# Modulated two-layer network: windowed attention, short convolution, gated feed-forward blocks

A Trainium2 kernel in Tile, and a series of changes to it. Each change is traced through the code, then its result is given.

The kernel normalises and modulates the input, runs windowed attention with a sink, and then runs a gated convolutional feed-forward block, a short-convolution mixer and a second feed-forward block. Most weight matmuls split both operands into a high and a low float32r part and sum three products in PSUM. The strings `START` and `HEADS` are unrolled into calls; those of `HEADS` interleave projections, scores, values and normalisation with `ada_step`, which accumulates modulation vectors into `aacc` tiles. Scores leave PSUM through a vector minimum and a scalar exponential, and the probabilities are transposed on the PE and multiplied with `V` into the bank `po`. Tile derives the semaphores from the reads and writes of each tile, and tiles of one tag share a fixed number of slots.

## The inputs

The reference program's inputs, by name, type and shape:

~~~text
x: float32 [1, 512, 1024]
c: float32 [1, 1024]
ctx: float32 [1, 256, 1024]
c_ctx: float32 [1024]
ada_w: float32 [2, 1024, 6144]
ada_b: float32 [2, 6144]
norm_mix: float32 [2, 1024]
norm_ffn: float32 [2, 1024]
ffn_w_up: float32 [2, 1024, 5632]
ffn_conv: float32 [2, 3, 5632]
ffn_w_down: float32 [2, 2816, 1024]
win_w_qkv: float32 [1, 1024, 1536]
win_q_norm: float32 [1, 64]
win_k_norm: float32 [1, 64]
win_sink: float32 [1, 16]
win_w_o: float32 [1, 1024, 1024]
sc_w_in: float32 [1, 1024, 3072]
sc_conv: float32 [1, 3, 1024]
sc_w_out: float32 [1, 1024, 1024]
ax_w_qkv: float32 [0, 1024, 1536]
ax_q_norm: float32 [0, 128]
ax_k_norm: float32 [0, 128]
ax_w_o: float32 [0, 1024, 1024]
ml_w_in: float32 [0, 1024, 3088]
ml_b_gate: float32 [0, 16]
ml_h_norm: float32 [0, 256]
ml_w_out: float32 [0, 1024, 1024]
~~~

## The kernel

This version passes the check below.

~~~python
from contextlib import ExitStack
import concourse.bass as bass
import concourse.tile as tile
from concourse import mybir
from concourse._compat import with_exitstack
F32 = mybir.dt.float32
F32R = mybir.dt.float32r
DEP = mybir.DependencyInfo(mybir.DependencyClass.Sync, mybir.DependencyReason.DATA)
AF = mybir.ActivationFunctionType
ALU = mybir.AluOpType
AX = mybir.AxisListType
PSUM = bass.MemoryType.PSUM
P = 128
T = 512
NCTX = 256
D = 1024
KT = D // P
NB = T // P
NH = 16
NKV = 4
HD = 64
DFF = 2816
NF = DFF // P
EPS = 1e-6
NEG = -1e30
LAT_SLOT = (0, 1, 4, 5)
CTX_SLOT = (2, 3)
WIN0 = (0, 0, 1, 2)
WINN = (4, 5, 5, 4)
MASK0 = (5, 2, 2, 0)
HOOK_AT = 6
COLS_AT = (5, 8, 11, 14, 17, 19, 21)
HALF_AT = 2
KEY_BLOCKS = ((0, 2), (0, 3), (0, 4), (0, 4), (1, 4), (2, 4))
PC = {}
_n = 0
for _k, _w in (("c", 16), ("gmix", 16), ("adab", 2 * 6 * KT), ("gffn", 16), ("fconv", 2 * 3 * 2 * NF), ("sconv", 3 * KT),
               ("sink", NH), ("qn", HD), ("qns", HD), ("kn", HD), ("kns", HD)):
    PC[_k] = (_n, _w)
    _n += _w
NPC = _n
NPC0 = PC["gffn"][0]
START = """
    x0 x1 x2 x3 a0 w0 k24 a1 s0 r0 a2 a3 g0 w1 c0 k6 c1 g1 m0 a4 g2 s1 g3 a5 l0 a6 m1 l1 m2 w2 m3 l2 g4 r1 m4 n0 s2 a7 n1 n2 l3 l4
    g5 t0 w3 t1 m5 n3 g6 m6 t2 l5 n4 s3 g7 t3 m7 t4 n5 l6 l7 n6 n7 t5 t6 t7 p0
"""
HEADS = """
    q0 h0 a s0.0 s0.1 s0.3 s0.2 h1 s1.0 s1.1 s1.3 q2 a s1.2 s2.1 s2.3 s2.2 q1 v0.2 q3 v0.0 v0.3 s3.1 a h2 s2.0 a s3.0 s3.2 r0 v0.1 a
    s3.3 v0.4 v0.5 f0 a s4.1 s4.0 s4.3 h3 v1.2 v1.3 a s4.2 s5.1 s5.0 a v1.0 s5.2 v1.1 s5.3 v1.4 v1.5 r1 a s6.0 s6.1 f1 s6.3 h4 a s6.2
    v2.3 a v2.2 s7.0 a A r2 s7.1 s7.3 s7.2 a v2.0 v2.1 v2.4 v2.5 s8.0 f2 a h5 s8.2 v3.3 s8.3 v3.0 s8.1 a s9.0 a s9.1 s9.3 v3.2 v3.1 r3
    a a s9.2 v3.4 s10.0 s10.1 s10.3 v3.5 s10.2 v4.2 f3 h6 v4.3 a v4.1 s11.0 s11.1 s11.3 s11.2 r4 s13.1 v4.0 v4.4 s12.3 a A s12.2 a v4.5
    f4 h7 a v5.3 v5.2 s12.0 s13.0 s12.1 a s13.3 v5.1 a v5.0 s13.2 v5.4 v5.5 r5 f5 s14.0 s14.3 s14.1 s14.2 L v6.2 v6.3 s15.0 W s15.1 r6
    s15.3 s15.2 v6.0 v6.1 v6.4 v6.5 v7.2 v7.3 v7.0 A v7.1 r7 v7.4 f6 v7.5 f7
"""
@with_exitstack
def kernel_body(ctx: ExitStack, tc: tile.TileContext, xT, ctxT, par_d, rope_d, mask_d, ident_d,
                         ada0_d, ada_d, wqkv_d, wo_d, wup_d, wdown_d, wsc_d, wsco_d, out_d):
    nc = tc.nc
    vec, act, pool, pe, sp = nc.vector, nc.scalar, nc.gpsimd, nc.tensor, nc.sync
    cp = ctx.enter_context(tc.tile_pool(name="const", bufs=1))
    wp = ctx.enter_context(tc.tile_pool(name="work", bufs=1))
    rg = ctx.enter_context(tc.tile_pool(name="ring", bufs=1))
    pp = ctx.enter_context(tc.tile_pool(name="psum", bufs=1, space=PSUM))
    uid = [0]
    def nm(s):
        uid[0] += 1
        return f"{s}{uid[0]}"
    BANKS = {"pt": 3, "oa": 1, "qt": 1}
    spool = [None]
    def bank(tag):
        if tag == "s":
            return spool[0].tile([P, 512], F32, tag="s", name=nm("ps_s"), bufs=3)
        return pp.tile([P, 512], F32, tag=tag, name=nm("ps_" + tag), bufs=BANKS[tag])
    def three_banks():
        return tc.tile_pool(name=nm("three"), bufs=1, space=PSUM, reuse_waits="tile")
    ring = ["s", "s", "s", "oa", "pt", "pt", "pt", "qt"]
    ringpos = [0]
    def nbank():
        t = ring[ringpos[0] % 8]
        ringpos[0] += 1
        return bank(t)
    def g(dt=F32R):
        return wp.tile([P, 512], dt, tag="g", name=nm("g"), bufs=18)
    def tmp(dt=F32):
        return wp.tile([P, 512], dt, tag="t", name=nm("t"), bufs=4)
    def small(n, name, bufs=4):
        return wp.tile([P, n], F32, tag=name, name=nm(name), bufs=bufs)
    par = cp.tile([P, NPC], F32, name="par")
    ident = cp.tile([P, P], F32, name="ident")
    ones = cp.tile([P, P], F32, name="ones")
    epst = cp.tile([P, 1], F32, name="epst")
    mhalf = cp.tile([P, 8], F32, name="mhalf")
    warm = cp.tile([P, 1], F32, name="warm")
    ada = [cp.tile([P, 6, KT], F32, name=f"ada{i}") for i in range(2)]
    adac = cp.tile([P, 2, KT], F32, name="adac")
    smod = cp.tile([P, 5, KT], F32, name="smod")
    cs = cp.tile([P, KT, 2], F32, name="cs")
    def pc(name, i, n=1):
        o = PC[name][0] + i
        return par[:, o:o + n]
    sp.dma_start(out=par[:, 0:NPC0], in_=par_d[:, 0:NPC0])
    pool.memset(ones, 1.0 / D)
    pool.memset(epst, EPS)
    pool.memset(mhalf, -0.5)
    act.activation(out=cs.rearrange("p k j -> p j k"), in_=pc("c", 0, 16).rearrange("p (j k) -> p j k", j=2), func=AF.Silu)
    act.activation(out=warm, in_=epst, func=AF.Sqrt)
    def split(raw, hi, lo):
        act.copy(out=hi, in_=raw)
        vec.tensor_tensor(out=lo, in0=raw, in1=hi.bitcast(F32), op=ALU.subtract)
    ring_pools = [(rg, "A")] * 4
    wcount = [0]
    def wraw(src, n=1024):
        raw = rg.tile([P, 1024], F32, tag="wraw", name=nm("wraw"), bufs=4)
        sp.dma_start(out=raw[:, :n], in_=src)
        return raw
    splits = [0, 0]
    def wpiece(src, n=1024, raw=None):
        raw = wraw(src, n) if raw is None else raw
        p, t = ring_pools[wcount[0] % len(ring_pools)]
        nb = sum(r[1] == t for r in ring_pools)
        wcount[0] += 1
        hi = p.tile([P, 1024], F32R, tag="whi" + t, name=nm("whi"), bufs=nb)
        lo = p.tile([P, 1024], F32R, tag="wlo" + t, name=nm("wlo"), bufs=nb)
        parts = 1
        if splits[0] > 0:
            splits[0] -= 1
        elif splits[1] > 0:
            splits[1] -= 1
            parts = 2
        for i in range(0, n, n // parts):
            cl = slice(i, i + n // parts)
            split(raw[:, cl], hi[:, cl], lo[:, cl])
        return hi, lo
    def mm3(ps, wh, wl, ah, al, start, stop):
        pe.matmul(out=ps, lhsT=wh, rhs=ah, start=start, stop=False)
        pe.matmul(out=ps, lhsT=wh, rhs=al, start=False, stop=False)
        pe.matmul(out=ps, lhsT=wl, rhs=ah, start=False, stop=stop)
    def sumsq_add(acc, x, first, eng):
        if first:
            act.activation(out=acc, in_=x, func=AF.Square)
            return
        n = x.shape[-1]
        sq = tmp()
        act.activation(out=sq[:, :n], in_=x, func=AF.Square)
        eng.tensor_tensor(out=acc, in0=acc, in1=sq[:, :n], op=ALU.add)
    def rstd(acc, late=False, tag=None):
        n = acc.shape[-1]
        nb = n // P
        ps = bank(tag) if tag else nbank()
        for b in range(nb):
            pe.matmul(out=ps[:, b:b + 1], lhsT=acc[:, b * P:(b + 1) * P], rhs=ones[:, 0:1], start=True, stop=True)
        c_ = small(NB, "rcol")[:, :nb]
        if late:
            vec.tensor_scalar(out=c_, in0=ps[:, :nb], scalar1=EPS, scalar2=None, op0=ALU.add)
            pool.tensor_tensor(out=c_, in0=c_, in1=mhalf[:, :nb], op=ALU.pow)
        else:
            act.activation(out=c_, in_=ps[:, :nb], func=AF.Sqrt, bias=epst, scale=1.0)
            vec.reciprocal(out=c_, in_=c_)
        ps = bank(tag) if tag else nbank()
        for b in range(nb):
            pe.transpose(out=ps[:, b * P:(b + 1) * P], in_=c_[:, b:b + 1].broadcast_to([P, P]), identity=ident)
        r = tmp()[:, :n]
        act.copy(out=r, in_=ps[:, :n])
        return r
    def modulate(x, r, s, sh, hi, lo):
        n = tmp()[:, :x.shape[-1]]
        vec.scalar_tensor_tensor(out=n, in0=x, scalar=s, in1=r, op0=ALU.mult, op1=ALU.mult)
        act.activation(out=hi, in_=n, func=AF.Identity, scale=1.0, bias=sh)
        vec.scalar_tensor_tensor(out=lo, in0=n, scalar=sh, in1=hi.bitcast(F32), op0=ALU.add, op1=ALU.subtract)
    adastate = {}
    def ada_step(layer, ch, kt, pin=False):
        raws = []
        for half in range(2):
            w = adastate["raw"]()
            sp.dma_start(out=w, in_=ada_d[layer, ch, kt, :, half * 512:(half + 1) * 512])
            raws.append(w)
        if kt == 0:
            adastate["acc"] = [adastate["acc_alloc"]() for _ in range(2)]
        acc = adastate["acc"]
        for half in range(2):
            w, a = raws[half], acc[half]
            c_ = cs[:, kt, 0:1]
            if kt == 0:
                ins = pool.tensor_scalar(out=a, in0=w, scalar1=c_, scalar2=1.0, op0=ALU.mult, op1=ALU.mult)
                if pin and half == 0:
                    tc.keep_in_program_order(ins)
            else:
                pool.tensor_scalar(out=w, in0=w, scalar1=c_, scalar2=1.0, op0=ALU.mult, op1=ALU.mult)
                pool.tensor_tensor(out=a, in0=a, in1=w, op=ALU.add)
        if kt == KT - 1:
            adadone.append((layer, ch, acc))
    adadone = []
    def ada_cols():
        layer, ch, acc = adadone.pop(0)
        for half in range(2):
            ps = bank("qt")
            for i in range(4):
                pe.transpose(out=ps[:, i * P:(i + 1) * P], in_=acc[half][:, i * P:(i + 1) * P], identity=ident)
            col = ada[layer][:, ch, half * 4:half * 4 + 4]
            vec.tensor_reduce(out=col, in_=ps.rearrange("p (a b) -> p a b", a=4), axis=AX.X, op=ALU.add)
            vec.tensor_tensor(out=col, in0=col, in1=pc("adab", (layer * 6 + ch) * KT + half * 4, 4), op=ALU.add)
    def scale_cols(dst, sc, gain):
        vec.scalar_tensor_tensor(out=dst, in0=sc, scalar=1.0, in1=gain, op0=ALU.add, op1=ALU.mult)
    a_hi = [None] * KT
    a_lo = [None] * KT
    c_hi = [None] * (KT // 2)
    c_lo = [None] * (KT // 2)
    o_hi = [None] * KT
    o_lo = [None] * KT
    with ExitStack() as attn:
        ep = attn.enter_context(tc.tile_pool(name="e", bufs=1, reuse_waits="tile"))
        def et(dt=F32):
            return ep.tile([P, 640], dt, tag="e", name=nm("e"), bufs=10)
        def act_cols(kt, b):
            if b < NB:
                return a_hi[kt][:, b * P:(b + 1) * P], a_lo[kt][:, b * P:(b + 1) * P]
            o = (kt % 2) * NCTX + (b - NB) * P
            return c_hi[kt // 2][:, o:o + P], c_lo[kt // 2][:, o:o + P]
        def qkv_k(ps, w, kt, b):
            wh, wl = w
            i = kt % 2
            ah, al = act_cols(kt, b)
            whk, wlk = wh[:, i * 512:(i + 1) * 512], wl[:, i * 512:(i + 1) * 512]
            pe.matmul(out=ps, lhsT=ah, rhs=whk, start=(kt == 0), stop=False)
            pe.matmul(out=ps, lhsT=ah, rhs=wlk, start=False, stop=False)
            pe.matmul(out=ps, lhsT=al, rhs=whk, start=False, stop=(kt == KT - 1))
        sctx = ExitStack()
        spool[0] = sctx.enter_context(three_banks())
        with tc.tile_pool(name="start", bufs=1, reuse_waits="tile") as st:
            x = st.tile([P, KT, T], F32, name="x")
            cx = st.tile([P, KT, NCTX], F32, name="cx")
            sp.dma_start(out=ident, in_=ident_d)
            c32 = st.tile([P, KT, 32], F32, name="c32")
            vec.memset(c32, 0.0)
            vec.tensor_copy(out=c32[:, :, 0:2], in_=cs)
            sel = st.tile([P, 2], F32, name="sel")
            vec.tensor_reduce(out=sel, in_=ident.rearrange("p (j t) -> p t j", j=4)[:, 0:2, :], axis=AX.X, op=ALU.add)
            gws, kvraw, kvw, rs = {}, [], [], {}
            accs = {}
            psk = []
            def keep_warm(n):
                ps = bank("pt")
                for _ in range(n):
                    tc.keep_in_program_order(pe.matmul(out=ps[:, 0:P], lhsT=ones, rhs=ones, start=True, stop=True))
            def load_x(i):
                sp.dma_start(out=x[:, 2 * i:2 * i + 2, :], in_=xT[:, 2 * i:2 * i + 2, :])
            def load_ctx(i):
                sp.dma_start(out=cx[:, 4 * i:4 * i + 4, :], in_=ctxT[:, 4 * i:4 * i + 4, :])
            def load_ada(e):
                gws[e] = []
                for i in range(2):
                    gws[e].append(st.tile([P, 1024], F32, tag="gw", name=nm("gw"), bufs=8))
                    sp.dma_start(out=gws[e][i], in_=ada0_d[e, i])
            def load_w(i):
                kvraw.append(wraw(wqkv_d[2, i]))
            def load_par(i):
                sp.dma_start(out=par[:, NPC0:], in_=par_d[:, NPC0:])
            def split_w(i):
                kvw.append(wpiece(None, 1024, kvraw[i]))
            def rms(i):
                src, n = ((x, T), (cx, NCTX))[i]
                acc = tmp()[:, :n]
                for kt in range(KT):
                    sumsq_add(acc, src[:, kt, :], kt == 0, vec)
                rs[i] = rstd(acc, tag="pt" if i else "s")
            def gemv(e):
                ps = bank("qt")
                for kt in range(KT):
                    c0 = kt % 4 * 32
                    pe.matmul(out=ps[c0:c0 + 32, 0:256], lhsT=c32[:, kt, :], rhs=gws[e][kt // 4][:, kt % 4 * 256:kt % 4 * 256 + 256],
                              start=(kt < 4), stop=(kt >= 4))
                row = st.tile([P, 256], F32, tag="row", name=nm("row"), bufs=2)
                act.copy(out=row, in_=ps[:, 0:256])
                tp = bank("pt")
                for i in range(2):
                    pe.matmul(out=tp[:, 2 * i:2 * i + 2], lhsT=row[:, i * P:(i + 1) * P], rhs=sel, start=True, stop=True)
                ks = slice(e, e + 1)
                bias = pc("adab", 0, 16).rearrange("p (c k) -> p c k", c=2)[:, :, ks]
                cols = tp[:, 0:4].rearrange("p (c k t) -> p c k t", c=2, k=1)
                for t, dst in ((0, ada[0][:, 0:2, ks]), (1, adac[:, :, ks])):
                    vec.tensor_tensor(out=dst, in0=cols[:, :, :, t], in1=bias, op=ALU.add)
                    scale_cols(smod[:, t, ks], dst[:, 1, :], pc("gmix", e, 1))
            def prep(kt):
                a_hi[kt], a_lo[kt] = g(), g()
                modulate(x[:, kt, :], rs[0], smod[:, 0, kt:kt + 1], ada[0][:, 0, kt:kt + 1], a_hi[kt], a_lo[kt])
            def prep_ctx(kt):
                if kt % 2 == 0:
                    c_hi[kt // 2], c_lo[kt // 2] = et(F32R), et(F32R)
                cl = slice(kt % 2 * NCTX, kt % 2 * NCTX + NCTX)
                modulate(cx[:, kt, :], rs[1], smod[:, 1, kt:kt + 1], adac[:, 0, kt:kt + 1], c_hi[kt // 2][:, cl], c_lo[kt // 2][:, cl])
            def kv(kt, bs):
                if not psk:
                    psk.extend(bank(t) for t in ("s", "s", "s", "pt", "pt", "oa"))
                for b in bs:
                    qkv_k(psk[b], kvw[kt // 2], kt, b)
            steps = dict(k=keep_warm, x=load_x, c=load_ctx, a=load_ada, w=load_w, p=load_par, s=split_w, r=rms, g=gemv, m=prep, n=prep_ctx,
                         l=lambda kt: kv(kt, range(NB)), t=lambda kt: kv(kt, range(NB, 6)))
            for step in START.split():
                steps[step[0]](int(step[1:]))
        ap = attn.enter_context(tc.tile_pool(name="attn", bufs=1, reuse_waits="tile"))
        def q2t(dt=F32R):
            return ap.tile([P, 512], dt, tag="q2", name=nm("q2"), bufs=4)
        adastate["raw"] = lambda: ap.tile([P, 512], F32, tag="araw", name=nm("araw"), bufs=4)
        adastate["acc_alloc"] = lambda: ap.tile([P, 512], F32, tag="aacc", name=nm("adaacc"), bufs=4)
        asteps = [(0, ch, kt) for ch in (2, 3, 4) for kt in range(KT)]
        rope = tmp().rearrange("p (a b d) -> p a b d", a=2, b=NB)
        sp.dma_start(out=rope, in_=rope_d)
        mask = ap.tile([P, 9, P], F32, name="mask")
        pool.memset(mask, 0.0)
        sp.dma_start(out=mask[:, 2, :], in_=mask_d[:, 0, :])
        sp.dma_start(out=mask[:, 6, :], in_=mask_d[:, 1, :])
        tabs = {}
        for w in ("q", "k"):
            tt = ap.tile([P, 2, NB, HD], F32, name="tabq") if w == "q" else \
                ap.tile([P, 512], F32, tag="pf", name="tabk", bufs=3).rearrange("p (a b d) -> p a b d", a=2, b=NB)
            cosg, sing = tt[:, 0], tt[:, 1]
            vec.tensor_tensor(out=cosg, in0=rope[:, 0], in1=pc(w + "n", 0, HD).unsqueeze(1).broadcast_to([P, NB, HD]), op=ALU.mult)
            vec.tensor_tensor(out=sing, in0=rope[:, 1], in1=pc(w + "ns", 0, HD).unsqueeze(1).broadcast_to([P, NB, HD]), op=ALU.mult)
            tabs[w] = (cosg, sing)
        nsink = ap.tile([P, NH], F32, name="nsink")
        vec.tensor_scalar(out=nsink, in0=pc("sink", 0, NH), scalar1=-1.0, scalar2=None, op0=ALU.mult)
        KA = [ap.tile([P, 6 * P], F32R, name=f"KA{i}") for i in range(NKV)]
        KB = [ap.tile([P, 6 * P], F32R, name=f"KB{i}") for i in range(NKV)]
        V = ap.tile([P, 6, NKV, HD], F32, name="V")
        qr = [ap.tile([P, NB, 512], F32, name=f"qr{i}") for i in range(2)]
        nrq = ap.tile([P, NH, NB], F32, name="nrq")
        def head_sumsq(ps, nh, out):
            sq = tmp()
            act.activation(out=sq[:, :nh * HD], in_=ps, func=AF.Square)
            vec.tensor_reduce(out=out, in_=sq[:, :nh * HD].rearrange("p (h d) -> p h d", h=nh), axis=AX.X, op=ALU.add)
        def inv_rms(ss, out, scale, n):
            v = small(n, f"v{n}", 1)
            t = small(n, f"w{n}", 1)
            vec.tensor_scalar(out=v, in0=ss, scalar1=1.0 / (HD * scale * scale), scalar2=EPS / (scale * scale), op0=ALU.mult, op1=ALU.add)
            act.activation(out=t, in_=v, func=AF.Sqrt)
            vec.reciprocal(out=out, in_=t)
            vec.tensor_tensor(out=t, in0=out, in1=out, op=ALU.mult)
            vec.tensor_tensor(out=t, in0=t, in1=v, op=ALU.mult)
            vec.tensor_scalar(out=t, in0=t, scalar1=-0.5, scalar2=1.5, op0=ALU.mult, op1=ALU.add)
            vec.tensor_tensor(out=out, in0=out, in1=t, op=ALU.mult)
        def inv_rms_late(ps, out):
            ss = small(8, "ss")
            head_sumsq(ps, 8, ss)
            vec.tensor_scalar(out=ss, in0=ss, scalar1=64.0 / HD, scalar2=EPS * 64.0, op0=ALU.mult, op1=ALU.add)
            pool.tensor_tensor(out=ss, in0=ss, in1=mhalf, op=ALU.pow)
            pool.tensor_scalar(out=out, in0=ss, scalar1=-1.0, scalar2=1.0, op0=ALU.mult, op1=ALU.mult)
        def do_rope(src, tab, b, nh, out):
            cosg, sing = tab
            n = nh * HD
            m1, m2 = tmp(), tmp()
            s4 = src.rearrange("p (h t d) -> p h t d", h=nh, t=2)
            d4 = m2[:, :n].rearrange("p (h t d) -> p h t d", h=nh, t=2)
            vec.tensor_tensor(out=m1[:, :n].rearrange("p (h d) -> p h d", h=nh), in0=src.rearrange("p (h d) -> p h d", h=nh),
                              in1=cosg[:, b, :].unsqueeze(1).broadcast_to([P, nh, HD]), op=ALU.mult)
            for t in range(2):
                vec.tensor_tensor(out=d4[:, :, t, :], in0=s4[:, :, 1 - t, :],
                                  in1=sing[:, b, t * 32:t * 32 + 32].unsqueeze(1).broadcast_to([P, nh, 32]), op=ALU.mult)
            pool.tensor_tensor(out=out, in0=m1[:, :n], in1=m2[:, :n], op=ALU.add)
        q0w = [wpiece(wqkv_d[0, q]) for q in range(4)]
        krs = []
        ssk = small(6 * NKV, "ssk", 1)
        rk = small(6 * NKV, "rk", 1)
        for b in range(6):
            head_sumsq(psk[b][:, 0:256], NKV, ssk[:, b * NKV:(b + 1) * NKV])
        inv_rms(ssk, rk, 1.0, 6 * NKV)
        for b in range(6):
            ps = psk[b]
            kn = et()
            vec.tensor_tensor(out=kn[:, 0:256].rearrange("p (h d) -> p h d", h=NKV), in0=ps[:, 0:256].rearrange("p (h d) -> p h d", h=NKV),
                              in1=rk[:, b * NKV:(b + 1) * NKV].unsqueeze(2).broadcast_to([P, NKV, HD]), op=ALU.mult)
            j = LAT_SLOT[b] if b < NB else CTX_SLOT[b - NB]
            act.copy(out=V[:, j], in_=ps[:, 256:512].rearrange("p (h d) -> p h d", h=NKV))
            if b < NB:
                do_rope(kn[:, 0:256], tabs["k"], b, NKV, kn[:, 256:512])
            else:
                vec.tensor_tensor(out=kn[:, 256:512].rearrange("p (h d) -> p h d", h=NKV), in0=kn[:, 0:256].rearrange("p (h d) -> p h d", h=NKV),
                                  in1=pc("kn", 0, HD).unsqueeze(1).broadcast_to([P, NKV, HD]), op=ALU.mult)
            krs.append(kn)
        def transpose_keys():
            korder = (0, 1, 4, 5, 2, 3)
            for pair in range(NKV // 2):
                for half in range(2):
                    ps = bank("pt")
                    n = 4 if half == 0 else 2
                    for i in range(n):
                        b = korder[half * 4 + i]
                        pe.transpose(out=ps[:, i * P:(i + 1) * P], in_=krs[b][:, 256 + pair * P:256 + (pair + 1) * P], identity=ident)
                    cl = slice(half * 512, half * 512 + n * P)
                    for t in range(2):
                        own, oth = (slice(0, HD), slice(HD, P)) if t == 0 else (slice(HD, P), slice(0, HD))
                        ka, kb = KA[2 * pair + t], KB[2 * pair + t]
                        act.copy(out=ka[own, cl], in_=ps[own, :n * P])
                        vec.tensor_tensor(out=kb[own, cl], in0=ps[own, :n * P], in1=ka[own, cl].bitcast(F32), op=ALU.subtract)
                        if half:
                            sp.dma_start(out=ka[oth].bitcast(F32), in_=ka[own].bitcast(F32))
                            sp.dma_start(out=kb[oth].bitcast(F32), in_=kb[own].bitcast(F32))
        ssq = small(8 * NB, "ssq", 1)
        rq0 = small(8 * NB, "rq0", 1)
        psq = []
        def q0_block(b):
            psq.append(bank(("qt", "pt", "s", "s")[b]))
            for kt in range(KT):
                qkv_k(psq[b], q0w[kt // 2], kt, b)
        def q0_rope(b):
            head_sumsq(psq[b], 8, ssq[:, b * 8:(b + 1) * 8])
            do_rope(psq[b], tabs["q"], b, 8, qr[0][:, b, :])
        w1 = []
        for step in "0 1 a k 2 b 3 w c d".split():
            if step == "k":
                transpose_keys()
            elif step == "w":
                w1 += [wpiece(wqkv_d[1, q]) for q in range(4)]
            elif step in "0123":
                q0_block(int(step))
            else:
                q0_rope("abcd".index(step))
        inv_rms(ssq, rq0, 0.125, 8 * NB)
        vec.tensor_scalar(out=nrq[:, 0:8, :].rearrange("p h b -> p b h"), in0=rq0.rearrange("p (b h) -> p b h", b=NB), scalar1=-1.0, scalar2=None, op0=ALU.mult)
        sctx.close()
        sq = attn.enter_context(three_banks())
        def q1_block(b):
            ps = bank("oa" if b == 1 else "pt")
            for kt in range(KT):
                qkv_k(ps, w1[kt // 2], kt, b)
            inv_rms_late(ps, nrq[:, 8:16, b])
            do_rope(ps, tabs["q"], b, 8, qr[1][:, b, :])
        def head_pair(h):
            c, col = h // 8, (h % 8) * HD
            ps = bank("qt")
            for b in range(NB):
                pe.transpose(out=ps[:, b * P:(b + 1) * P], in_=qr[c][:, b, col:col + P], identity=ident)
            res = []
            for t in range(2):
                own, oth = (slice(0, HD), slice(HD, P)) if t == 0 else (slice(HD, P), slice(0, HD))
                q2 = q2t()
                act.copy(out=q2[own], in_=ps[own])
                vec.tensor_tensor(out=q2[oth], in0=ps[own], in1=q2[own].bitcast(F32), op=ALU.subtract)
                res.append(q2)
            return res
        q2s, heads, pairs = {}, {}, {}
        def score(h, b):
            kv, t = h // 4, h % 2
            if h // 2 not in pairs:
                pairs[h // 2] = dict(den=small(2 * NB, "den", 3).rearrange("p (b t) -> p b t", t=2),
                                     dsk=small(2 * NB, "dsk", 3).rearrange("p (b t) -> p b t", t=2), po=None, left=6)
            if h not in heads:
                heads[h] = dict(e=[None] * NB, nmx=small(NB, "nmx"), left=NB)
            pair, head = pairs[h // 2], heads[h]
            q2, nmx = q2s[h], head["nmx"]
            eb = head["e"][b] = et()
            n = WINN[b] * P
            mb = mask[:, MASK0[b]:MASK0[b] + WINN[b], :].rearrange("p a b -> p (a b)")
            np_, w = (1, 512) if n == 512 else (2, 320)
            s = sq.tile([P, np_, 512], F32, tag=f"s{np_}", name=nm("ps_s"), bufs=1)
            qs = slice(b * P, (b + 1) * P)
            for i in range(np_):
                ks = slice(WIN0[b] * P + i * w, WIN0[b] * P + i * w + w)
                pe.matmul(out=s[:, i, :w], lhsT=q2[:, qs], rhs=KA[kv][:, ks], start=True, stop=False)
                pe.matmul(out=s[:, i, :w], lhsT=q2[:, qs], rhs=KB[kv][:, ks], start=False, stop=True)
            vec.tensor_tensor_reduce(out=eb[:, :n].rearrange("p (a b) -> p a b", a=np_), in0=s[:, :, :w],
                                     in1=mb[:, :n].rearrange("p (a b) -> p a b", a=np_), scale=nrq[:, h, b:b + 1],
                                     scalar=nsink[:, h:h + 1], op0=ALU.add, op1=ALU.min, accum_out=nmx[:, b:b + 1])
            act.activation(out=eb[:, :n], in_=eb[:, :n], func=AF.Exp, scale=-1.0, bias=nmx[:, b:b + 1],
                           accum_out=pair["den"][:, b, t:t + 1])
            head["left"] -= 1
            if not head["left"]:
                act.activation(out=pair["dsk"][:, :, t], in_=nmx, func=AF.Exp, scale=1.0, bias=pc("sink", h))
        def value(p, j):
            pair = pairs[p]
            if pair["po"] is None:
                pair["po"] = bank("oa")
            po = pair["po"]
            kv = p // 2
            first = pair["left"] == 6
            pair["left"] -= 1
            assert j in CTX_SLOT or not first
            b0, b1 = KEY_BLOCKS[j]
            n = b1 - b0
            both = n == 2
            pfs = []
            for t in range(2):
                if t == 0 or not both:
                    pt = bank("pt")
                    pf = ap.tile([P, 512], F32, tag="pf", name=nm("pf"), bufs=3)
                off = t * 2 * P if both else 0
                for b in range(b0, b1):
                    o = (j - WIN0[b]) * P
                    q = off + (b - b0) * P
                    pe.transpose(out=pt[:, q:q + P], in_=heads[2 * p + t]["e"][b][:, o:o + P], identity=ident)
                pfs.append(pf[:, off:off + n * P])
                if t or not both:
                    w = 512 if both else n * P
                    if j in CTX_SLOT:
                        landed = vec.tensor_copy(out=pf[:, :w], in_=pt[:, :w])
                    else:
                        landed = act.copy(out=pf[:, :w], in_=pt[:, :w])
            for t in range(2):
                mm = pe.matmul(out=po[t * HD:(t + 1) * HD, b0 * P:b1 * P], lhsT=V[:, j, kv, :], rhs=pfs[t], start=first, stop=not pair["left"])
                if t == 0 and not both:
                    tc.add_manual_dep(mm.ins, landed.ins.name, DEP, reason="both heads at once")
        def inverse_sums(p):
            den = pairs[p]["den"]
            vec.tensor_tensor(out=den, in0=den, in1=pairs[p]["dsk"], op=ALU.add)
            vec.reciprocal(out=den, in_=den)
            ps = bank("qt")
            inv = tmp()
            act.copy(out=inv.rearrange("p (b t d) -> p b t d", b=NB, t=2), in_=den.unsqueeze(3).broadcast_to([P, NB, 2, HD]))
            for b in range(NB):
                pe.transpose(out=ps[:, b * P:(b + 1) * P], in_=inv[:, b * P:(b + 1) * P], identity=ident)
            R = pairs[p]["R"] = ap.tile([P, 512], F32, tag="R", name=nm("R"), bufs=1)
            act.copy(out=R, in_=ps)
        def normalise(p):
            on = tmp()
            vec.tensor_tensor(out=on, in0=pairs[p]["po"], in1=pairs[p]["R"], op=ALU.mult)
            o_hi[p], o_lo[p] = g(), g()
            act.copy(out=o_hi[p], in_=on)
            pool.tensor_tensor(out=o_lo[p], in0=on, in1=o_hi[p].bitcast(F32), op=ALU.subtract)
        for step in HEADS.split():
            k, a = step[0], step[1:].split(".")
            if k == "q":
                q1_block(int(a[0]))
            elif k == "h":
                i = int(a[0])
                q2s[2 * i], q2s[2 * i + 1] = head_pair(2 * i)
            elif k == "s":
                score(int(a[0]), int(a[1]))
            elif k == "v":
                value(int(a[0]), int(a[1]))
            elif k == "r":
                inverse_sums(int(a[0]))
            elif k == "f":
                normalise(int(a[0]))
            elif k == "a":
                ada_step(*asteps.pop(0), pin=len(asteps) == 23)
            elif k == "A":
                ada_cols()
            elif k == "L":
                lead = [wpiece(wo_d[m]) for m in range(4)]
            elif k == "W":
                lead_raw = [wraw(wo_d[m]) for m in range(4, KT)]
        assert not asteps
    with tc.tile_pool(name="ffn", bufs=1, reuse_waits="tile") as fp, three_banks() as sp3:
        spool[0] = sp3
        ring_pools += [(fp, "B")] * 3
        wcount[0] = 4
        adastate["raw"] = lambda: fp.tile([P, 512], F32, tag="araw", name=nm("araw"), bufs=4)
        adastate["acc_alloc"] = lambda: fp.tile([P, 512], F32, tag="aacc", name=nm("adaacc"), bufs=4)
        def f(dt=F32):
            return fp.tile([P, 512], dt, tag="f", name=nm("f"), bufs=10)
        def at():
            return fp.tile([P, 512], F32R, tag="a", name=nm("a"), bufs=16)
        HALVES = (slice(0, T // 2), slice(T // 2, T))
        FULL = slice(0, T)
        def proj(pieces, ah, al, halves=False, group=None, hook=None):
            n = len(pieces)
            nk = len(ah)
            group = n if group is None else group
            banks = [nbank() for _ in pieces]
            for hf in (HALVES if halves else (FULL,)):
                for m0 in range(0, n, group):
                    for kt in range(nk):
                        if hook is not None and kt == HOOK_AT and hf.start == 0:
                            hook()
                        ks = slice(kt * P, (kt + 1) * P)
                        for m in range(m0, m0 + group):
                            wh, wl = pieces[m]
                            mm3(banks[m][:, hf], wh[:, ks], wl[:, ks], ah[kt][:, hf], al[kt][:, hf], kt == 0, kt == nk - 1)
            return banks
        def conv(out, src, taps):
            act.activation(out=out, in_=src, func=AF.Identity, scale=taps[1])
            vec.scalar_tensor_tensor(out=out[:, 1:T], in0=src[:, 0:T - 1], scalar=taps[0], in1=out[:, 1:T], op0=ALU.mult, op1=ALU.add)
            vec.scalar_tensor_tensor(out=out[:, 0:T - 1], in0=src[:, 1:T], scalar=taps[2], in1=out[:, 0:T - 1], op0=ALU.mult, op1=ALU.add)
        h = []
        for m in range(KT):
            t = fp.tile([P, 512], F32, tag="h", name=nm("h"), bufs=8)
            sp.dma_start(out=t, in_=xT[:, m, :])
            h.append(t)
        def residual(m, ps, gate, cl=FULL):
            vec.scalar_tensor_tensor(out=h[m][:, cl], in0=ps[:, cl], scalar=gate[:, m:m + 1], in1=h[m][:, cl], op0=ALU.mult, op1=ALU.add)
        def norm_begin(slot, shift):
            return {"acc": f(), "slot": slot, "shift": shift, "ah": [at() for _ in range(KT)], "al": [at() for _ in range(KT)]}
        def norm_half(n, hf):
            r = rstd(n["acc"][:, hf], n["slot"] > 2)
            for kt in range(KT):
                modulate(h[kt][:, hf], r, smod[:, n["slot"], kt:kt + 1], n["shift"][:, kt:kt + 1], n["ah"][kt][:, hf], n["al"][kt][:, hf])
        def out_proj(src, n, ah, al, gate, nxt=None, last=False, lead=(), tail_w=None):
            def done(m, cl):
                if nxt is not None:
                    sumsq_add(nxt["acc"][:, cl], h[m][:, cl], m == 0, pool if m < 3 else vec)
                elif last:
                    sp.dma_start(out=out_d[:, m, cl], in_=h[m][:, cl])
            nk = n // P
            if lead:
                ps = proj(lead, ah, al)
                for m in range(len(lead)):
                    residual(m, ps[m], gate)
                    done(m, FULL)
            tail = 4 if nxt is not None or last else 0
            for m in range(len(lead), KT - tail):
                ps = proj([wpiece(src(m), n)], ah, al)[0]
                residual(m, ps, gate)
                done(m, FULL)
            if not tail:
                return
            ms = list(range(KT - tail, KT))
            pieces = [wpiece(src(m), n) for m in ms] if tail_w is None else tail_w
            banks = [nbank() for m in ms]
            for hf in HALVES:
                for i, m in enumerate(ms):
                    if nxt is not None and hf.start and i == HALF_AT:
                        norm_half(nxt, HALVES[0])
                    for kt in range(nk):
                        ks = slice(kt * P, (kt + 1) * P)
                        mm3(banks[i][:, hf], pieces[i][0][:, ks], pieces[i][1][:, ks], ah[kt][:, hf], al[kt][:, hf], kt == 0, kt == nk - 1)
                    residual(m, banks[i], gate, hf)
                    done(m, hf)
        lead_tail = [wpiece(None, 1024, raw) for raw in lead_raw]
        scale_cols(smod[:, 2, :], ada[0][:, 4, :], pc("gffn", 0, 8))
        splits[:] = (3, 6)
        nf = norm_begin(2, ada[0][:, 3, :])
        out_proj(lambda m: wo_d[m], 1024, o_hi, o_lo, ada[0][:, 2, :], nf, False, lead, lead_tail)
        def ffn(layer, ah, al, tail, nxt, second):
            gate = ada[layer][:, 5, :]
            for third, (j0, j1) in enumerate(((0, 8), (8, 16), (16, NF))):
                hh, hl = [], []
                first = None
                for j in range(j0, j1):
                    if j == 0:
                        first = proj([wpiece(wup_d[layer, i]) for i in (0, NF, 1, NF + 1)], ah, al, True, 4, second)
                    if j < 2:
                        ps2 = first[2 * j:2 * j + 2]
                    else:
                        ps2 = [proj([wpiece(wup_d[layer, jj])], ah, al)[0] for jj in (j, j + NF)]
                    cv = []
                    for jj, ps in zip((j, j + NF), ps2):
                        t = f()
                        conv(t, ps, [pc("fconv", (layer * 3 + k) * 2 * NF + jj) for k in range(3)])
                        cv.append(t)
                    act.activation(out=cv[0], in_=cv[0], func=AF.Silu)
                    vec.tensor_tensor(out=cv[0], in0=cv[0], in1=cv[1], op=ALU.mult)
                    hi, lo = g(), g()
                    split(cv[0], hi, lo)
                    hh.append(hi)
                    hl.append(lo)
                    if tail is not None:
                        tail(j)
                fin = third == 2
                nx = nxt() if fin and nxt is not None else None
                out_proj(lambda m: wdown_d[layer, m, :, j0 * P:j1 * P], (j1 - j0) * P, hh, hl, gate, nx, fin)
            return nx
        fsteps = [(0, 5, kt) for kt in range(KT)] + [(1, ch, kt) for ch in (1, 0, 4, 3, 2, 5) for kt in range(KT)]
        def tail0(j):
            for _ in range(3 if j else 0):
                if fsteps:
                    ada_step(*fsteps.pop(0))
            if j in COLS_AT:
                ada_cols()
        def after_ffn0():
            assert not fsteps and not adadone
            scale_cols(smod[:, 3, :], ada[1][:, 1, :], pc("gmix", 8, 8))
            scale_cols(smod[:, 4, :], ada[1][:, 4, :], pc("gffn", 8, 8))
            return norm_begin(3, ada[1][:, 0, :])
        n1 = ffn(0, nf["ah"], nf["al"], tail0, after_ffn0, lambda: norm_half(nf, HALVES[1]))
        ah, al = n1["ah"], n1["al"]
        vh, vl = [], []
        second = lambda: norm_half(n1, HALVES[1])
        splits[:] = (3, 6)
        first = proj([wpiece(wsc_d[i]) for i in (KT, 2 * KT, KT + 1, 2 * KT + 1)], ah, al, True, 4, second)
        for i in range(KT):
            if i < 2:
                psc, psu = first[2 * i:2 * i + 2]
            else:
                psc, psu = [proj([wpiece(wsc_d[q * KT + i])], ah, al)[0] for q in (1, 2)]
            cg = f()
            act.copy(out=cg, in_=psc)
            vec.tensor_tensor(out=cg, in0=psu, in1=cg, op=ALU.mult)
            cv = f()
            conv(cv, cg, [pc("sconv", k * KT + i) for k in range(3)])
            psb = proj([wpiece(wsc_d[i])], ah, al)[0]
            vec.tensor_tensor(out=cv, in0=psb, in1=cv, op=ALU.mult)
            vh.append(g())
            vl.append(g())
            split(cv, vh[i], vl[i])
        n2 = norm_begin(4, ada[1][:, 3, :])
        out_proj(lambda m: wsco_d[m], 1024, vh, vl, ada[1][:, 2, :], n2)
        splits[:] = (3, 6)
        ffn(1, n2["ah"], n2["al"], None, None, lambda: norm_half(n2, HALVES[1]))
def kernel(**inputs):
    import numpy as np
    import concourse.bacc as bacc
    from concourse.bass_utils import run_bass_kernel_spmd
    inp = {k: np.asarray(v) for k, v in inputs.items()}
    def cols(v):
        return v.reshape(-1, P).T
    def mtiles(w):
        k, m = w.shape
        return np.ascontiguousarray(w.reshape(k // P, P, m // P, P).transpose(2, 1, 0, 3)).reshape(m // P, P, k)
    f32 = np.float32
    arrays = {}
    arrays["xT"] = np.ascontiguousarray(inp["x"][0].T.reshape(KT, P, T).transpose(1, 0, 2))
    arrays["ctxT"] = np.ascontiguousarray(inp["ctx"][0].T.reshape(KT, P, NCTX).transpose(1, 0, 2))
    qn, kn = inp["win_q_norm"][0], inp["win_k_norm"][0]
    rep = lambda v: np.broadcast_to(v[None, :], (P, v.shape[0]))
    swap = lambda v: np.concatenate([v[HD // 2:], v[:HD // 2]])
    arrays["par"] = np.ascontiguousarray(np.concatenate([
        cols(inp["c"][0]), cols(inp["c_ctx"]), cols(inp["norm_mix"].reshape(-1)), cols(inp["ada_b"].reshape(-1)),
        cols(inp["norm_ffn"].reshape(-1)), cols(inp["ffn_conv"].reshape(-1)), cols(inp["sc_conv"].reshape(-1)),
        rep(inp["win_sink"][0]), rep(qn), rep(swap(qn)), rep(kn), rep(swap(kn))], axis=1))
    assert arrays["par"].shape == (P, NPC)
    t = np.arange(T)
    nf = HD // 4
    inv = np.power(f32(10000.0), -np.arange(nf, dtype=f32) / f32(nf)).astype(f32)
    row, col = (t // 64).astype(f32), (t % 64).astype(f32)
    ang = np.concatenate([row[:, None] * inv, col[:, None] * inv], axis=1).astype(f32)
    cos, sin = np.cos(ang).astype(f32), np.sin(ang).astype(f32)
    cs = np.stack([np.concatenate([cos, cos], 1), np.concatenate([-sin, sin], 1)])
    arrays["rope"] = np.ascontiguousarray(cs.reshape(2, NB, P, HD).transpose(2, 0, 1, 3))
    r, c = np.arange(P)[:, None], np.arange(P)[None, :]
    arrays["mask"] = np.ascontiguousarray(np.stack([np.where(c < r, f32(NEG), f32(0)), np.where(c > r, f32(NEG), f32(0))], 1))
    arrays["ident"] = np.eye(P, dtype=f32)
    aw = inp["ada_w"].reshape(2, KT, P, 6, D)
    a0 = aw[0, :, :, 0:2].reshape(2, 4, P, 2, KT, P)
    arrays["ada0"] = np.ascontiguousarray(a0.transpose(4, 0, 2, 1, 3, 5)).reshape(KT, 2, P, 1024)
    arrays["ada"] = np.ascontiguousarray(aw.transpose(0, 3, 1, 2, 4))
    wq = inp["win_w_qkv"][0].reshape(4, 2, P, 3, 512)
    arrays["wqkv"] = np.ascontiguousarray(wq.transpose(3, 0, 2, 1, 4)).reshape(3, 4, P, 1024)
    arrays["wo"] = mtiles(inp["win_w_o"][0])
    arrays["wup"] = np.stack([mtiles(inp["ffn_w_up"][i]) for i in range(2)])
    arrays["wdown"] = np.stack([mtiles(inp["ffn_w_down"][i]) for i in range(2)])
    arrays["wsc"] = mtiles(inp["sc_w_in"][0])
    arrays["wsco"] = mtiles(inp["sc_w_out"][0])
    nc = bacc.Bacc("TRN2", target_bir_lowering=False, num_devices=1)
    args = {}
    for k, a in arrays.items():
        args[k] = nc.dram_tensor("in_" + k, a.shape, mybir.dt.from_np(a.dtype), kind="ExternalInput").ap()
    out = nc.dram_tensor("out_hT", (P, KT, T), F32, kind="ExternalOutput").ap()
    with tile.TileContext(nc) as tc:
        kernel_body(tc, args["xT"], args["ctxT"], args["par"], args["rope"], args["mask"], args["ident"],
                             args["ada0"], args["ada"], args["wqkv"], args["wo"], args["wup"], args["wdown"],
                             args["wsc"], args["wsco"], out)
    res = run_bass_kernel_spmd(nc, [{"in_" + k: a for k, a in arrays.items()}], core_ids=[0])
    hT = np.asarray(res.results[0]["out_hT"])
    return np.ascontiguousarray(hT.transpose(1, 0, 2).reshape(D, T).T)[None]
~~~

## The check

Each version is built for the chip and then run in the instruction-level simulator with its race detector on. The run must end, and the outputs must be finite and agree with the reference within bounds. A version can fail by a data race (a PSUM bank conflict among them), a semaphore race, a deadlock, NaN or inf, wrong values, a read of memory that it has not written, or a refusal by the build. The simulator fills memory that was never written with NaN and refuses most reads of bytes that still belong to an earlier tile. Tile gives a tile its slot at its first write; tiles of one tag take their slots in the order in which the code first writes them, while other ready work may be reordered; a deadlock over slots is found when the kernel is built.

## Change 1, to the kernel above

~~~diff
--- before.py
+++ after.py
@@ -544,7 +544,7 @@
         ring_pools += [(fp, "B")] * 3
         wcount[0] = 4
         adastate["raw"] = lambda: fp.tile([P, 512], F32, tag="araw", name=nm("araw"), bufs=4)
-        adastate["acc_alloc"] = lambda: fp.tile([P, 512], F32, tag="aacc", name=nm("adaacc"), bufs=4)
+        adastate["acc_alloc"] = lambda: fp.tile([P, 512], F32, tag="aacc", name=nm("adaacc"), bufs=2)
         def f(dt=F32):
             return fp.tile([P, 512], dt, tag="f", name=nm("f"), bufs=10)
         def at():
@@ -615,6 +615,7 @@
                     residual(m, banks[i], gate, hf)
                     done(m, hf)
         lead_tail = [wpiece(None, 1024, raw) for raw in lead_raw]
+        adastate["eng"] = "pp"
         scale_cols(smod[:, 2, :], ada[0][:, 4, :], pc("gffn", 0, 8))
         splits[:] = (3, 6)
         nf = norm_begin(2, ada[0][:, 3, :])
~~~

The change gives the feed-forward `aacc` tag two slots in place of four and stores "pp" under `adastate["eng"]`. Two things are to be checked: whether the first writes of a channel's `aacc` tiles in `tail0` can get slots when the previous channel's tiles are read only at the `ada_cols` call named by `COLS_AT`, and whether every reader of `adastate` is indifferent to the new key.

`fsteps` holds 56 steps in seven channels, and `tail0` takes three per `j` from `j = 1`. Step 9, which first writes channel 1's two tiles, stands at `j = 3`, while channel 0 is read by the transposes at `j = 5`. The later pairs of first write and freeing read are 6 and 8, 9 and 11, 11 and 14, 14 and 17, 17 and 19.

With two slots, each of these pool writes waits for transposes coded after it. Those transposes need the old channel's last pool add, `ident` and the single `qt` bank, whose earlier tiles are emptied by reads coded before them, in `conv`, `residual`, `rstd` or an earlier `ada_cols`. While the pool waits, `araw` loads stop at four tiles. The `wraw` loads have their own slots and are ready work, so the matmuls proceed, the transposes run and the slots come free. Nothing on this path needs the new channel, so no circle closes.

`ada_step` reads `adastate["raw"]`, `adastate["acc_alloc"]` and `adastate["acc"]`, each by a literal key, and issues its pool operations directly for both halves. The store under "eng" emits no instruction.

Verdict: it passes the check.

Result: the version passed the check.

## Change 2, to the kernel above

~~~diff
--- before.py
+++ after.py
@@ -491,13 +491,11 @@
                 if t or not both:
                     w = 512 if both else n * P
                     if j in CTX_SLOT:
-                        landed = vec.tensor_copy(out=pf[:, :w], in_=pt[:, :w])
+                        vec.tensor_copy(out=pf[:, :w], in_=pt[:, :w])
                     else:
-                        landed = act.copy(out=pf[:, :w], in_=pt[:, :w])
+                        act.copy(out=pf[:, :w], in_=pt[:, :w])
             for t in range(2):
-                mm = pe.matmul(out=po[t * HD:(t + 1) * HD, b0 * P:b1 * P], lhsT=V[:, j, kv, :], rhs=pfs[t], start=first, stop=not pair["left"])
-                if t == 0 and not both:
-                    tc.add_manual_dep(mm.ins, landed.ins.name, DEP, reason="both heads at once")
+                pe.matmul(out=po[t * HD:(t + 1) * HD, b0 * P:b1 * P], lhsT=V[:, j, kv, :], rhs=pfs[t], start=first, stop=not pair["left"])
         def inverse_sums(p):
             den = pairs[p]["den"]
             vec.tensor_tensor(out=den, in0=den, in1=pairs[p]["dsk"], op=ALU.add)
~~~

The change removes the manual dependency that made the first head's matmul in `value` wait for the copy `landed` of the second head's `pf`. Two things are to be checked: whether each matmul into `po` is still ordered after the copy that fills the `pf` it reads, and whether the two heads' accumulation groups in `po` keep their sums in whatever order their matmuls now run.

When a key slot covers three or four query blocks, each head has its own `pt` and `pf`: transposes fill `pt`, a copy writes `pf[:, :w]`, and the matmul takes `rhs=pfs[t]`, a view of that tile. When it covers two blocks, one copy with `w = 512` fills both halves of one `pf`, and both matmuls read it. Each matmul therefore reads a tile that its copy wrote, and Tile turns that read after write into a wait on the copying engine. The removed edge tied the first head to the second head's tile, which it does not read.

The outputs are `po[t * HD:(t + 1) * HD, ...]`: partitions 0–63 for `t = 0` and 64–127 for `t = 1`, which are quadrants 0–1 and 2–3. The Trainium skill, "PSUM — Partial Sum Buffer", states that a `first_mm` matmul clears written-bits only in the quadrants it writes and that groups in different quadrants are independent.

Within one head, the opening slot is 2 or 3, whose `KEY_BLOCKS` entry `(0, 4)` covers all 512 columns. Every later matmul overlaps it and is ordered behind it, so both sums survive either order of heads.

Verdict: it passes the check.

Result: the version passed the check.

## Change 3, on top of change 2

~~~diff
--- before.py
+++ after.py
@@ -5,7 +5,6 @@
 from concourse._compat import with_exitstack
 F32 = mybir.dt.float32
 F32R = mybir.dt.float32r
-DEP = mybir.DependencyInfo(mybir.DependencyClass.Sync, mybir.DependencyReason.DATA)
 AF = mybir.ActivationFunctionType
 ALU = mybir.AluOpType
 AX = mybir.AxisListType
@@ -168,7 +167,7 @@
         act.activation(out=hi, in_=n, func=AF.Identity, scale=1.0, bias=sh)
         vec.scalar_tensor_tensor(out=lo, in0=n, scalar=sh, in1=hi.bitcast(F32), op0=ALU.add, op1=ALU.subtract)
     adastate = {}
-    def ada_step(layer, ch, kt, pin=False):
+    def ada_step(layer, ch, kt):
         raws = []
         for half in range(2):
             w = adastate["raw"]()
@@ -180,18 +179,18 @@
         for half in range(2):
             w, a = raws[half], acc[half]
             c_ = cs[:, kt, 0:1]
-            if kt == 0:
-                ins = pool.tensor_scalar(out=a, in0=w, scalar1=c_, scalar2=1.0, op0=ALU.mult, op1=ALU.mult)
-                if pin and half == 0:
-                    tc.keep_in_program_order(ins)
+            if adastate["eng"][half] == "v":
+                if kt == 0:
+                    vec.tensor_scalar(out=a, in0=w, scalar1=c_, scalar2=None, op0=ALU.mult)
+                else:
+                    vec.scalar_tensor_tensor(out=a, in0=w, scalar=c_, in1=a, op0=ALU.mult, op1=ALU.add)
+            elif kt == 0:
+                pool.tensor_scalar(out=a, in0=w, scalar1=c_, scalar2=1.0, op0=ALU.mult, op1=ALU.mult)
             else:
                 pool.tensor_scalar(out=w, in0=w, scalar1=c_, scalar2=1.0, op0=ALU.mult, op1=ALU.mult)
                 pool.tensor_tensor(out=a, in0=a, in1=w, op=ALU.add)
-        if kt == KT - 1:
-            adadone.append((layer, ch, acc))
-    adadone = []
-    def ada_cols():
-        layer, ch, acc = adadone.pop(0)
+        if kt < KT - 1:
+            return
         for half in range(2):
             ps = bank("qt")
             for i in range(4):
@@ -301,7 +300,8 @@
         def q2t(dt=F32R):
             return ap.tile([P, 512], dt, tag="q2", name=nm("q2"), bufs=4)
         adastate["raw"] = lambda: ap.tile([P, 512], F32, tag="araw", name=nm("araw"), bufs=4)
-        adastate["acc_alloc"] = lambda: ap.tile([P, 512], F32, tag="aacc", name=nm("adaacc"), bufs=4)
+        adastate["eng"] = "vp"
+        adastate["acc_alloc"] = lambda: ap.tile([P, 512], F32, tag="aacc", name=nm("adaacc"), bufs=2)
         asteps = [(0, ch, kt) for ch in (2, 3, 4) for kt in range(KT)]
         rope = tmp().rearrange("p (a b d) -> p a b d", a=2, b=NB)
         sp.dma_start(out=rope, in_=rope_d)
@@ -501,11 +501,11 @@
             vec.tensor_tensor(out=den, in0=den, in1=pairs[p]["dsk"], op=ALU.add)
             vec.reciprocal(out=den, in_=den)
             ps = bank("qt")
-            inv = tmp()
+            inv = ap.tile([P, 512], F32, tag="inv", name=nm("inv"), bufs=1)
             act.copy(out=inv.rearrange("p (b t d) -> p b t d", b=NB, t=2), in_=den.unsqueeze(3).broadcast_to([P, NB, 2, HD]))
             for b in range(NB):
                 pe.transpose(out=ps[:, b * P:(b + 1) * P], in_=inv[:, b * P:(b + 1) * P], identity=ident)
-            R = pairs[p]["R"] = ap.tile([P, 512], F32, tag="R", name=nm("R"), bufs=1)
+            R = pairs[p]["R"] = ap.tile([P, 512], F32, tag="R", name=nm("R"), bufs=2)
             act.copy(out=R, in_=ps)
         def normalise(p):
             on = tmp()
@@ -513,6 +513,7 @@
             o_hi[p], o_lo[p] = g(), g()
             act.copy(out=o_hi[p], in_=on)
             pool.tensor_tensor(out=o_lo[p], in0=on, in1=o_hi[p].bitcast(F32), op=ALU.subtract)
+        adastate["eng"] = "vp"
         for step in HEADS.split():
             k, a = step[0], step[1:].split(".")
             if k == "q":
@@ -529,9 +530,7 @@
             elif k == "f":
                 normalise(int(a[0]))
             elif k == "a":
-                ada_step(*asteps.pop(0), pin=len(asteps) == 23)
-            elif k == "A":
-                ada_cols()
+                ada_step(*asteps.pop(0))
             elif k == "L":
                 lead = [wpiece(wo_d[m]) for m in range(4)]
             elif k == "W":
@@ -542,7 +541,7 @@
         ring_pools += [(fp, "B")] * 3
         wcount[0] = 4
         adastate["raw"] = lambda: fp.tile([P, 512], F32, tag="araw", name=nm("araw"), bufs=4)
-        adastate["acc_alloc"] = lambda: fp.tile([P, 512], F32, tag="aacc", name=nm("adaacc"), bufs=4)
+        adastate["acc_alloc"] = lambda: fp.tile([P, 512], F32, tag="aacc", name=nm("adaacc"), bufs=2)
         def f(dt=F32):
             return fp.tile([P, 512], dt, tag="f", name=nm("f"), bufs=10)
         def at():
@@ -613,6 +612,7 @@
                     residual(m, banks[i], gate, hf)
                     done(m, hf)
         lead_tail = [wpiece(None, 1024, raw) for raw in lead_raw]
+        adastate["eng"] = "pp"
         scale_cols(smod[:, 2, :], ada[0][:, 4, :], pc("gffn", 0, 8))
         splits[:] = (3, 6)
         nf = norm_begin(2, ada[0][:, 3, :])
@@ -646,15 +646,13 @@
                 nx = nxt() if fin and nxt is not None else None
                 out_proj(lambda m: wdown_d[layer, m, :, j0 * P:j1 * P], (j1 - j0) * P, hh, hl, gate, nx, fin)
             return nx
-        fsteps = [(0, 5, kt) for kt in range(KT)] + [(1, ch, kt) for ch in (1, 0, 4, 3, 2, 5) for kt in range(KT)]
+        fsteps = [(0, 5, kt) for kt in range(KT)] + [(1, ch, kt) for ch in range(6) for kt in range(KT)]
         def tail0(j):
             for _ in range(3 if j else 0):
                 if fsteps:
                     ada_step(*fsteps.pop(0))
-            if j in COLS_AT:
-                ada_cols()
         def after_ffn0():
-            assert not fsteps and not adadone
+            assert not fsteps
             scale_cols(smod[:, 3, :], ada[1][:, 1, :], pc("gmix", 8, 8))
             scale_cols(smod[:, 4, :], ada[1][:, 4, :], pc("gffn", 8, 8))
             return norm_begin(3, ada[1][:, 0, :])
~~~

The change folds `ada_cols` into `ada_step`, lets the vector engine accumulate one half during attention, cuts `aacc` to two slots, and gives `inv` its own tag and `R` two slots. Two things are to be checked: whether both `aacc` slots can be freed by `ada_step`'s transposes before the next channel's first writes, and whether every `ada` column is written before its readers, with "A" left in `HEADS`.

A channel owns two `aacc` tiles, first written at `kt == 0`: during attention by the vector engine for half 0 and the pool engine for half 1, in the feed-forward part by the pool engine for both. At `kt == 7` the same call issues the transposes of both tiles, so all readers of channel c precede channel c+1's first writes in code, at steps 8 and 9 for the first channel. The transposes wait for the last accumulations and for the one `qt` bank, whose earlier tiles are emptied by reads that stand before them. Both slots come free without needing the next channel. In "attn" the new `inv` tile and the second `R` slot add 4 KiB per partition, and two fewer `aacc` slots remove 4 KiB.

`HEADS` holds 24 `a` steps, so `ada[0]` chunks 2, 3 and 4 are written during attention, before the "ffn" pool reads them. "A" matches none of the branches and falls through. In `tail0`, chunk 5 of layer 0 completes at `j = 3`, before the first `out_proj` after `j = 7`. Step 56 falls at `j = 19`, before `after_ffn0` and the later gates read `ada[1]`.

Verdict: it passes the check.

Result: the version passed the check.

## Change 4, on top of change 3

~~~diff
--- before.py
+++ after.py
@@ -28,7 +28,6 @@
 WINN = (4, 5, 5, 4)
 MASK0 = (5, 2, 2, 0)
 HOOK_AT = 6
-COLS_AT = (5, 8, 11, 14, 17, 19, 21)
 HALF_AT = 2
 KEY_BLOCKS = ((0, 2), (0, 3), (0, 4), (0, 4), (1, 4), (2, 4))
 PC = {}
@@ -44,12 +43,12 @@
     g5 t0 w3 t1 m5 n3 g6 m6 t2 l5 n4 s3 g7 t3 m7 t4 n5 l6 l7 n6 n7 t5 t6 t7 p0
 """
 HEADS = """
-    q0 h0 a s0.0 s0.1 s0.3 s0.2 h1 s1.0 s1.1 s1.3 q2 a s1.2 s2.1 s2.3 s2.2 q1 v0.2 q3 v0.0 v0.3 s3.1 a h2 s2.0 a s3.0 s3.2 r0 v0.1 a
-    s3.3 v0.4 v0.5 f0 a s4.1 s4.0 s4.3 h3 v1.2 v1.3 a s4.2 s5.1 s5.0 a v1.0 s5.2 v1.1 s5.3 v1.4 v1.5 r1 a s6.0 s6.1 f1 s6.3 h4 a s6.2
-    v2.3 a v2.2 s7.0 a A r2 s7.1 s7.3 s7.2 a v2.0 v2.1 v2.4 v2.5 s8.0 f2 a h5 s8.2 v3.3 s8.3 v3.0 s8.1 a s9.0 a s9.1 s9.3 v3.2 v3.1 r3
-    a a s9.2 v3.4 s10.0 s10.1 s10.3 v3.5 s10.2 v4.2 f3 h6 v4.3 a v4.1 s11.0 s11.1 s11.3 s11.2 r4 s13.1 v4.0 v4.4 s12.3 a A s12.2 a v4.5
-    f4 h7 a v5.3 v5.2 s12.0 s13.0 s12.1 a s13.3 v5.1 a v5.0 s13.2 v5.4 v5.5 r5 f5 s14.0 s14.3 s14.1 s14.2 L v6.2 v6.3 s15.0 W s15.1 r6
-    s15.3 s15.2 v6.0 v6.1 v6.4 v6.5 v7.2 v7.3 v7.0 A v7.1 r7 v7.4 f6 v7.5 f7
+    q0 h0 a s0.0 s0.1 s0.3 s0.2 h1 s1.0 s1.1 s1.3 q2 a s1.2 s2.1 s2.3 s2.2 q1 v0.2 q3 v0.0 v0.3 s3.1 a h2 s2.0 a s3.0 s3.2 r0 v0.1
+    a s3.3 v0.4 v0.5 f0 a s4.1 s4.0 s4.3 h3 v1.2 v1.3 a s4.2 s5.1 s5.0 a v1.0 s5.2 v1.1 s5.3 v1.4 v1.5 r1 a s6.0 s6.1 f1 s6.3 h4 a
+    s6.2 v2.3 a v2.2 s7.0 a r2 s7.1 s7.3 s7.2 a v2.0 v2.1 v2.4 v2.5 s8.0 f2 a h5 s8.2 v3.3 s8.3 v3.0 s8.1 a s9.0 a s9.1 s9.3 v3.2
+    v3.1 r3 a a s9.2 v3.4 s10.0 s10.1 s10.3 v3.5 s10.2 v4.2 f3 h6 v4.3 a v4.1 s11.0 s11.1 s11.3 s11.2 r4 s13.1 v4.0 v4.4 s12.3 a
+    s12.2 a v4.5 f4 h7 a v5.3 v5.2 s12.0 s13.0 s12.1 a s13.3 v5.1 a v5.0 s13.2 v5.4 v5.5 r5 f5 s14.0 s14.3 s14.1 s14.2 L v6.2 v6.3
+    s15.0 W s15.1 r6 s15.3 s15.2 v6.0 v6.1 v6.4 v6.5 v7.2 v7.3 v7.0 v7.1 r7 v7.4 f6 v7.5 f7
 """
 @with_exitstack
 def kernel_body(ctx: ExitStack, tc: tile.TileContext, xT, ctxT, par_d, rope_d, mask_d, ident_d,
@@ -501,11 +500,11 @@
             vec.tensor_tensor(out=den, in0=den, in1=pairs[p]["dsk"], op=ALU.add)
             vec.reciprocal(out=den, in_=den)
             ps = bank("qt")
-            inv = ap.tile([P, 512], F32, tag="inv", name=nm("inv"), bufs=1)
+            inv = tmp()
             act.copy(out=inv.rearrange("p (b t d) -> p b t d", b=NB, t=2), in_=den.unsqueeze(3).broadcast_to([P, NB, 2, HD]))
             for b in range(NB):
                 pe.transpose(out=ps[:, b * P:(b + 1) * P], in_=inv[:, b * P:(b + 1) * P], identity=ident)
-            R = pairs[p]["R"] = ap.tile([P, 512], F32, tag="R", name=nm("R"), bufs=2)
+            R = pairs[p]["R"] = ap.tile([P, 512], F32, tag="R", name=nm("R"), bufs=1)
             act.copy(out=R, in_=ps)
         def normalise(p):
             on = tmp()
~~~

The change takes `inv` from `tmp()` again, gives `R` one slot in place of two, and drops `COLS_AT` and the "A" tokens. Two things are to be checked: whether the `R` of `r7` can get the single slot when `f6`, which reads the previous `R`, comes later in `HEADS`, and whether `inv` and `on` can take `t` slots in code order without a cycle of waits.

The order in `HEADS` is `r0 f0 r1 f1` and so on to `r5 f5`, then `r6`, `r7`, `f6`, `f7`. Only `r7` writes an `R` while the previous one is still unread. Its `act.copy(out=R, in_=ps)` waits for the multiplication in `f6`, which needs `po` of pair 6, the finished `R` of pair 6 and a `t` slot for `on`. None of these comes from the new `R`, so the vector multiplication runs as ready work and frees the slot.

The last `t` tiles of attention in code order are `on` of pair 5, `inv` of 6, `inv` of 7, `on` of 6 and `on` of 7, over four slots. Each `inv` is released by its four transposes into `qt`, before the copy into `R`. The `inv` of pair 7 needs the sums of heads 14 and 15, whose `e` slots come free through the `v5` and `v6` transposes, and those do not wait for `f6`. When `on` of pair 6 asks, the listed tiles before it hold at most three slots, and every read of an earlier tile stands before `f6` and does not wait for it, so the fourth comes free. The waits run one way.

Verdict: it passes the check.

Result: the version passed the check.
